# Rescheduling of the memory K/V projection inside the RWKV rounds: block order, delayed spill stores, and PE chunks split in two

A Trainium2 kernel in raw Bass, reviewed for correctness before it was run.

## The reference

~~~python
import jax, jax.numpy as jnp
from jax import lax
import numpy as np
D_MODEL = 2048
BATCH = 1
SEQ = 256
DEPTH = 1
MEM_LEN = 256
HEAD_DIM = 64
RWKV_WIDTH = D_MODEL // 2
RWKV_HEADS = RWKV_WIDTH // HEAD_DIM
DECAY_LORA = max(32, int(round(1.8 * RWKV_WIDTH ** 0.5 / 32)) * 32)
AAA_LORA = max(32, int(round(1.8 * RWKV_WIDTH ** 0.5 / 32)) * 32)
GATE_LORA = max(32, int(round(0.6 * RWKV_WIDTH ** 0.8 / 32)) * 32)
GN_EPS = 64e-5
SWA_WIDTH = D_MODEL - RWKV_WIDTH
SWA_Q_HEADS = SWA_WIDTH // HEAD_DIM
SWA_KV_HEADS = max(1, SWA_Q_HEADS // 8)
SWA_GROUP = SWA_Q_HEADS // SWA_KV_HEADS
WINDOW = 128
BLOCK = 128
ROPE_THETA = 10000.0
SHIFT_COLS = 3 * RWKV_WIDTH + DECAY_LORA + AAA_LORA + GATE_LORA
SWA_COLS = SWA_WIDTH + 2 * SWA_KV_HEADS * HEAD_DIM
IN_COLS = SHIFT_COLS + SWA_COLS
XATTN_HEADS = 4
XATTN_HEAD_DIM = D_MODEL // XATTN_HEADS
D_FF = ((8 * D_MODEL // 3 + 255) // 256) * 256
RMS_EPS = 1e-6
NEG_INF = -1e30
kernel_name = 'hymba_rwkv7_swa_sink_macaron_layer'
def _rmsnorm(x, g):
    xf = x.astype(jnp.float32)
    y = xf * lax.rsqrt(jnp.mean(xf * xf, axis=-1, keepdims=True) + RMS_EPS)
    return (y * g.astype(jnp.float32)).astype(x.dtype)
def _swiglu(h, w_gate, w_up, w_down):
    return (jax.nn.silu(h @ w_gate) * (h @ w_up)) @ w_down
def _rope(t, pos):
    hd = t.shape[-1]
    inv_freq = ROPE_THETA ** (-jnp.arange(0, hd, 2, dtype=jnp.float32) / hd)
    ang = pos[:, None] * inv_freq[None, :]
    cos = jnp.cos(ang)[None, :, None, :]
    sin = jnp.sin(ang)[None, :, None, :]
    tf = t.astype(jnp.float32)
    t1, t2 = tf[..., : hd // 2], tf[..., hd // 2:]
    return jnp.concatenate([t1 * cos - t2 * sin, t2 * cos + t1 * sin], axis=-1).astype(t.dtype)
def _rwkv7_time_mix(z, w0, decay_up, a0, aaa_up, gate_up, k_k, k_a, r_k, lnx_w, lnx_b):
    out_dtype = z.dtype
    f32 = jnp.float32
    z = z.astype(f32)
    B, T, _ = z.shape
    C, H, N = RWKV_WIDTH, RWKV_HEADS, HEAD_DIM
    cuts = [C, 2 * C, 3 * C, 3 * C + DECAY_LORA, 3 * C + DECAY_LORA + AAA_LORA]
    r, k, v, wd, ad, gd = jnp.split(z, cuts, axis=-1)
    w = -jax.nn.softplus(-(w0.astype(f32) + jnp.tanh(wd) @ decay_up.astype(f32))) - 0.5
    a = jax.nn.sigmoid(a0.astype(f32) + ad @ aaa_up.astype(f32))
    g = jax.nn.sigmoid(gd) @ gate_up.astype(f32)
    kk = (k * k_k.astype(f32)).reshape(B, T, H, N)
    kk = kk / jnp.maximum(jnp.sqrt(jnp.sum(kk * kk, axis=-1, keepdims=True)), 1e-12)
    k = k * (1.0 + (a - 1.0) * k_a.astype(f32))
    heads = lambda t: t.reshape(B, T, H, N)
    r_h, k_h, v_h, a_h = heads(r), heads(k), heads(v), heads(a)
    decay = jnp.exp(-jnp.exp(heads(w)))
    tm = lambda t: jnp.swapaxes(t, 0, 1)
    seq_in = (tm(r_h), tm(decay), tm(k_h), tm(v_h), tm(-kk), tm(kk * a_h))
    def step(S, inp):
        r_t, w_t, k_t, v_t, a_t, b_t = inp
        sa = jnp.einsum('bhij,bhj->bhi', S, a_t)
        S = S * w_t[:, :, None, :] + sa[..., None] * b_t[:, :, None, :] + v_t[..., None] * k_t[:, :, None, :]
        return S, jnp.einsum('bhij,bhj->bhi', S, r_t)
    S0 = jnp.zeros((B, H, N, N), f32)
    _, y = lax.scan(step, S0, seq_in)
    y = tm(y)
    mu = jnp.mean(y, axis=-1, keepdims=True)
    var = jnp.mean(jnp.square(y - mu), axis=-1, keepdims=True)
    y = (y - mu) * lax.rsqrt(var + GN_EPS) * lnx_w.astype(f32).reshape(H, N) + lnx_b.astype(f32).reshape(H, N)
    y = y + jnp.sum(r_h * k_h * r_k.astype(f32), axis=-1, keepdims=True) * v_h
    return (y.reshape(B, T, C) * g).astype(out_dtype)
def _swa_gqa_sinks(q, k, v, sinks):
    B, T, _, hd = q.shape
    nb = T // BLOCK
    qb = q.reshape(B, nb, BLOCK, SWA_KV_HEADS, SWA_GROUP, hd)
    def band(t):
        tb = t.reshape(B, nb, BLOCK, SWA_KV_HEADS, hd)
        prev = jnp.pad(tb[:, :-1], ((0, 0), (1, 0), (0, 0), (0, 0), (0, 0)))
        return jnp.concatenate([prev, tb], axis=2)
    kb, vb = band(k), band(v)
    s = jnp.einsum('bnqhgd,bnkhd->bnhgqk', qb, kb).astype(jnp.float32) * (hd ** -0.5)
    blk = jnp.arange(nb)[:, None]
    qpos = blk * BLOCK + jnp.arange(BLOCK)[None, :]
    kpos = (blk - 1) * BLOCK + jnp.arange(2 * BLOCK)[None, :]
    diff = qpos[:, :, None] - kpos[:, None, :]
    valid = (diff >= 0) & (diff < WINDOW) & (kpos[:, None, :] >= 0)
    s = jnp.where(valid[None, :, None, None], s, NEG_INF)
    sink = jnp.broadcast_to(sinks.astype(jnp.float32).reshape(SWA_KV_HEADS, SWA_GROUP)[None, None, :, :, None, None],
                            s.shape[:-1] + (1,))
    p = jax.nn.softmax(jnp.concatenate([s, sink], axis=-1), axis=-1)[..., :-1]
    o = jnp.einsum('bnhgqk,bnkhd->bnqhgd', p.astype(v.dtype), vb)
    return o.reshape(B, T, SWA_Q_HEADS * hd)
def _memory_cross_attn(h, mem_n, w_xq, w_xkv, w_xo):
    B, T, _ = h.shape
    M = mem_n.shape[1]
    q = (h @ w_xq).reshape(B, T, XATTN_HEADS, XATTN_HEAD_DIM)
    k, v = jnp.split(mem_n @ w_xkv, 2, axis=-1)
    k = k.reshape(B, M, XATTN_HEADS, XATTN_HEAD_DIM)
    v = v.reshape(B, M, XATTN_HEADS, XATTN_HEAD_DIM)
    s = jnp.einsum('bthd,bmhd->bhtm', q, k).astype(jnp.float32) * (XATTN_HEAD_DIM ** -0.5)
    p = jax.nn.softmax(s, axis=-1).astype(v.dtype)
    o = jnp.einsum('bhtm,bmhd->bthd', p, v).reshape(B, T, D_MODEL)
    return o @ w_xo
def setup_inputs(seed: int = 0) -> dict:
    key = jax.random.key(seed)
    ks = iter(jax.random.split(key, 40))
    f32 = jnp.float32
    L, D, C = DEPTH, D_MODEL, RWKV_WIDTH
    nrm = lambda shape, scale: jax.random.normal(next(ks), shape, f32) * scale
    uni = lambda shape, lo, hi: jax.random.uniform(next(ks), shape, f32, lo, hi)
    gain = lambda shape: 1.0 + nrm(shape, 0.02)
    return {
        'x': nrm((BATCH, SEQ, D), 1.0),
        'mem': nrm((BATCH, MEM_LEN, D), 1.0),
        'f1_norm': gain((L, D)),
        'f1_gate': nrm((L, D, D_FF), D ** -0.5),
        'f1_up': nrm((L, D, D_FF), D ** -0.5),
        'f1_down': nrm((L, D_FF, D), D_FF ** -0.5),
        'mix_norm': gain((L, D)),
        'w_in': nrm((L, D, IN_COLS), D ** -0.5),
        'b_in_attn': nrm((L, SWA_COLS), 0.02),
        'rw_mu': uni((L, SHIFT_COLS), 0.0, 1.0),
        'rw_w0': uni((L, C), -6.0, -1.0),
        'rw_decay_up': nrm((L, DECAY_LORA, C), 0.1),
        'rw_a0': nrm((L, C), 0.1),
        'rw_aaa_up': nrm((L, AAA_LORA, C), 0.5 * AAA_LORA ** -0.5),
        'rw_gate_up': nrm((L, GATE_LORA, C), GATE_LORA ** -0.5),
        'rw_k_k': 0.85 + nrm((L, C), 0.02),
        'rw_k_a': 1.0 + nrm((L, C), 0.02),
        'rw_r_k': nrm((L, RWKV_HEADS, HEAD_DIM), 0.1),
        'rw_lnx_w': gain((L, C)),
        'rw_lnx_b': nrm((L, C), 0.02),
        'attn_sinks': nrm((L, SWA_Q_HEADS), 0.5),
        'w_out': nrm((L, D, D), D ** -0.5),
        'b_out': nrm((L, D), 0.02),
        'xa_norm': gain((L, D)),
        'mem_norm': gain((L, D)),
        'w_xq': nrm((L, D, D), D ** -0.5),
        'w_xkv': nrm((L, D, 2 * D), D ** -0.5),
        'w_xo': nrm((L, D, D), D ** -0.5),
        'f2_norm': gain((L, D)),
        'f2_gate': nrm((L, D, D_FF), D ** -0.5),
        'f2_up': nrm((L, D, D_FF), D ** -0.5),
        'f2_down': nrm((L, D_FF, D), D_FF ** -0.5),
        'final_norm': gain((D,)),
    }
def reference(x, mem, f1_norm, f1_gate, f1_up, f1_down, mix_norm, w_in, b_in_attn, rw_mu, rw_w0,
              rw_decay_up, rw_a0, rw_aaa_up, rw_gate_up, rw_k_k, rw_k_a, rw_r_k, rw_lnx_w, rw_lnx_b,
              attn_sinks, w_out, b_out, xa_norm, mem_norm, w_xq, w_xkv, w_xo, f2_norm, f2_gate, f2_up,
              f2_down, final_norm):
    B, T, _ = x.shape
    pos = jnp.arange(T, dtype=jnp.float32)
    kv_w = SWA_KV_HEADS * HEAD_DIM
    for l in range(DEPTH):
        x = x + 0.5 * _swiglu(_rmsnorm(x, f1_norm[l]), f1_gate[l], f1_up[l], f1_down[l])
        h = _rmsnorm(x, mix_norm[l])
        proj = h @ w_in[l]
        zr = proj[..., :SHIFT_COLS]
        zr_prev = jnp.pad(zr[:, :-1], ((0, 0), (1, 0), (0, 0)))
        zr = zr + (zr_prev - zr) * rw_mu[l]
        za = proj[..., SHIFT_COLS:] + b_in_attn[l]
        q = za[..., :SWA_WIDTH].reshape(B, T, SWA_Q_HEADS, HEAD_DIM)
        k = za[..., SWA_WIDTH:SWA_WIDTH + kv_w].reshape(B, T, SWA_KV_HEADS, HEAD_DIM)
        v = za[..., SWA_WIDTH + kv_w:].reshape(B, T, SWA_KV_HEADS, HEAD_DIM)
        y_rwkv = _rwkv7_time_mix(zr, rw_w0[l], rw_decay_up[l], rw_a0[l], rw_aaa_up[l], rw_gate_up[l],
                                 rw_k_k[l], rw_k_a[l], rw_r_k[l], rw_lnx_w[l], rw_lnx_b[l])
        y_swa = _swa_gqa_sinks(_rope(q, pos), _rope(k, pos), v, attn_sinks[l])
        x = x + jnp.concatenate([y_rwkv, y_swa], axis=-1) @ w_out[l] + b_out[l]
        x = x + _memory_cross_attn(_rmsnorm(x, xa_norm[l]), _rmsnorm(mem, mem_norm[l]), w_xq[l], w_xkv[l], w_xo[l])
        x = x + 0.5 * _swiglu(_rmsnorm(x, f2_norm[l]), f2_gate[l], f2_up[l], f2_down[l])
    return _rmsnorm(x, final_norm)
_drawn_inputs = setup_inputs
def setup_inputs(seed=0):
    import zlib
    import numpy as np
    out = dict(_drawn_inputs(seed))
    spreads = {}
    factors = {'f1_norm': 5.645,
     'mix_norm': 3.973,
     'b_in_attn': 20.941,
     'rw_decay_up': 4.302,
     'rw_a0': 3.842,
     'rw_k_k': 64.0,
     'rw_k_a': 7.731,
     'rw_lnx_w': 64.0,
     'rw_lnx_b': 64.0,
     'attn_sinks': 57.808,
     'b_out': 24.528,
     'xa_norm': 8.0,
     'mem_norm': 8.0,
     'f2_norm': 33.575,
     'final_norm': 7.538}
    for name, (base, spread) in spreads.items():
        noise = np.random.default_rng([zlib.crc32(name.encode()), seed]).standard_normal(out[name].shape)
        drawn = base * np.exp(spread * noise) if base else spread * noise
        out[name] = __import__('jax').numpy.asarray(drawn.astype(out[name].dtype))
    for name, factor in factors.items():
        out[name] = (out[name] * factor).astype(out[name].dtype)
    return out
~~~

## The kernel before

This version passed the check below.

Parts that the change does not touch are left out, as marked.

~~~python
from contextlib import ExitStack
import numpy as np
import concourse.bass as bass
from concourse import mybir
F32 = mybir.dt.float32
F32R = mybir.dt.float32r
ALU = mybir.AluOpType
ACT = mybir.ActivationFunctionType
AX_X = mybir.AxisListType.X
P = 128
D = 2048
T = 256
KT = D // P
D_FF = 5632
FT = D_FF // P
RMS_EPS = 1e-6
GN_EPS = 64e-5
HD = 64
C = 1024
UN = C // P
LORA_COL = 3 * C
GATE_COL = LORA_COL + 128
TAIL_COL = GATE_COL + 32
Q_COL = GATE_COL + 160
KV_COL = Q_COL + 1024
L = 64
TC = T // L
LEVELS = [2, 4, 8, 16, 32]
DECAY = float(np.exp(-0.5))
COLS = 2 * P
KC = 4
CHUNK = KC * COLS
RING = 4
LEAD = 3
STEPS = D_FF // COLS
PARAMS = [("f1_norm", 16), ("mix_norm", 16), ("mem_norm", 16), ("xa_norm", 16), ("f2_norm", 16), ("final_norm", 16),
          ("b_out", 16), ("b_q", 8), ("b_kv", 2), ("mu", 24), ("mu_lora", 2), ("mu_tail", 1), ("w0", 8), ("a0", 8),
          ("k_k", 8), ("k_a", 8), ("r_k", 8), ("lnx_w", 8), ("lnx_b", 8), ("sinks", 16)]
PCOL = {}
for _n, _k in PARAMS:
    PCOL[_n] = sum(k for _, k in PARAMS[:len(PCOL)])
NPAR = sum(k for _, k in PARAMS)
SWA_CONSTS = [("swap", 128), ("select", 512), ("cos", 256), ("sin", 256), ("band", 384)]
RW_CONSTS = [("stack", 64), ("same_head", 128), ("pair", 128), ("level", 640), ("pair_t", 64), ("before_t", 64),
# ... lines 45 to 82 left out
class Weights:
# ... lines 84 to 89 left out
    def count(self, v):
        return sum(self.real[u] for u in range(v % RING, min(v + 1, len(self.real)), RING))
    def uses(self, v, i=0, per=0):
        n = self.count(v)
        if isinstance(i, int) and i == 0:
            return n
        return i * (self.count(v + per) - n) + n
    def missing(self, v):
        return v >= len(self.real) or not self.real[v]
class Blocks:
    def __init__(self):
        self.pair = []
    def add(self, pairs, times=1):
        first = len(self.pair)
        self.pair += list(pairs) * times
        return first
    def before(self, b, i=0, nb=0):
        n = sum(q == self.pair[b] for q in self.pair[:b])
        if isinstance(i, int) and i == 0:
            return n
        return i * (sum(q == self.pair[b] for q in self.pair[:b + nb]) - n) + n
class Own:
    def __init__(self, sem):
        self.sem, self.n, self.i, self.per = sem, 0, 0, 0
    def __call__(self, eng):
        self.n += 1
        eng.wait_ge(self.sem, self.i * self.per + self.n if self.per else self.n)
    def rounds(self, i, per):
        self.i, self.per, self.start = i, per, self.n
    def end(self, rounds):
        assert self.n == self.start + self.per, (self.n - self.start, self.per)
        self.n, self.per = self.start + rounds * self.per, 0
def build(nc, A, out):
    W, B = Weights(), Blocks()
# ... lines 124 to 126 left out
    V_Q, B_Q = W.add(full, 4), B.add([0, 1], 2)
    V_KV, B_KV = W.add(full), B.add([0])
    V_LORA, B_LORA = W.add(full), B.add([1])
    V_TAIL, B_TAIL = W.add([True, True, False, False]), B.add([0])
    V_RKV, B_RKV = W.add(full, 12), B.add([1, 0, 1], 4)
    V_MEM, B_MEM = W.add(full, 16), B.add([0, 1], 8)
    V_OUT, B_OUT = W.add(full, 8), B.add([0, 1], 4)
    V_XQ, B_XQ = W.add(full, 8), B.add([0, 1], 4)
    V_XO, B_XO = W.add(full, 8), B.add([0, 1], 4)
# ... lines 136 to 140 left out
    with ctx:
        def sb(name, shape, dt=F32):
            return ctx.enter_context(nc.sbuf_tensor(name, shape, dt))
        sems = {}
        def S(name):
            if name not in sems:
                sems[name] = ctx.enter_context(nc.semaphore(name))
            return sems[name]
        def need(eng, i, *names):
            for n in names:
                eng.wait_ge(S(n), i + 1)
        raw = sb("raw", [P, RING, CHUNK])
        parts = sb("parts", [P, RING, KC, 2, COLS], F32R)
        xs = sb("xs", [P, KT, 2, T], F32R)
        par = sb("par", [P, NPAR])
# ... lines 156 to 168 left out
        HS_AT = KT * T
        M_WORDS = 27632
        at = -(-nc.sbuf_base // 32) * 32
        M = sb("M", [P, M_WORDS])
# ... lines 173 to 188 left out
        WORK = cursor[0]
# ... lines 190 to 206 left out
        Y_SWA = cursor[0]
# ... lines 208 to 218 left out
        WL = small[:, 64:72]
# ... lines 220 to 244 left out
        KX = view(KT * T, KT, T)
        VX = view(2 * D, 2, D)
        QX = view(KT * T, KT, T)
        SX = view(1024, 4, T)
        PX = view(1024, 4, T)
# ... lines 250 to 252 left out
        acc = [ctx.enter_context(nc.psum_tensor(f"acc{p}", [P, 2, 2, T], F32)) for p in range(2)]
        mid = ctx.enter_context(nc.psum_tensor("mid", [P, 4, 512], F32))
        bank = [mid[:, n, :] for n in range(4)]
        b8 = [bk.rearrange("p (u t) -> p u t", t=L) for bk in bank]
        b4 = [bk.rearrange("p (u t) -> p u t", t=P) for bk in bank]
        b2 = [bk.rearrange("p (u t) -> p u t", t=T) for bk in bank]
        two = [mid[:, 2 * n:2 * n + 2, :].rearrange("p b (u t) -> p (b u) t", t=P) for n in range(2)]
        dram_x = nc.dram_tensor("spill_x", (D, T), F32, kind="Internal").ap().rearrange("(t p) n -> p t n", p=P)
        dram_k = nc.dram_tensor("spill_k", (D, T), F32, kind="Internal").ap().rearrange("(t p) n -> p t n", p=P)
        dram_v = nc.dram_tensor("spill_v", (T, D), F32, kind="Internal").ap().rearrange("(t p) n -> p t n", p=P)
        dram_q = nc.dram_tensor("spill_q", (C, T), F32, kind="Internal").ap().rearrange("(t p) n -> p t n", p=P)
        out_v = out.rearrange("(t p) n -> p t n", p=P)
        raw_landed = [S(f"raw_landed{s}") for s in range(RING)]
        high_ready = [S(f"high_ready{s}") for s in range(RING)]
        low_ready = [S(f"low_ready{s}") for s in range(RING)]
        parts_used = [S(f"parts_used{s}") for s in range(RING)]
        bank_free = [S(f"bank_free{p}") for p in range(2)]
        low_copied = S("low_copied")
        own = Own(S("dve_step"))
        kv_spilled = [S(f"kv_spilled{p}") for p in range(2)]
        block = ctx.enter_context(nc.Block())
        def mem_block(n, c):
            if isinstance(c, int) and c == TC - 1:
                n = (0, 1, 3, 4)[n]
            return n >= 3, 0 if n == 0 else (c * 2 + n if n < 3 else c * 2 + (n - 3) + 8)
        def pc(name, k=0):
            a = PCOL[name] + k
            return par[:, bass.ds(a, 1)] if not isinstance(a, int) else par[:, a:a + 1]
        def plain(eng):
            eng.sem_inc(S("passed"), 1)
        def per_unit(name):
            return par[:, PCOL[name]:PCOL[name] + UN].unsqueeze(2).to_broadcast([P, UN, L])
        def rc(name):
            a, b = rwc[name]
            return rwt[:, a:b]
        def sc_(name):
            a, b = swc[name]
            return swt[:, a:b]
        def is_first(i):
            return isinstance(i, int) and i == 0
        def load(sp, v, src, i=0, per=0):
            s, n = v % RING, W.uses(v, i, per)
            if W.count(v) > 1:
                sp.wait_ge(low_ready[s], n - 1)
                if not isinstance(i, int):
                    plain(sp)
            sp.dma_start(raw[:, s, :].rearrange("p (t n) -> p t n", n=src.shape[2]), src).then_inc(raw_landed[s], 16)
        def split_high(act, v, i=0, per=0):
            if W.missing(v):
                return
            s, n = v % RING, W.uses(v, i, per)
            act.wait_ge(raw_landed[s], 16 * n)
            if W.count(v) > 1:
                act.wait_ge(parts_used[s], n - 1)
            act.activation(parts[:, s, :, 0, :], raw[:, s, :].rearrange("p (t n) -> p t n", n=COLS), ACT.Copy)\
               .then_inc(high_ready[s], 1)
        def split_low(dve, v, i=0, per=0):
            if W.missing(v):
                return
            s = v % RING
            dve.wait_ge(high_ready[s], W.uses(v, i, per))
            dve.tensor_tensor(parts[:, s, :, 1, :], raw[:, s, :].rearrange("p (t n) -> p t n", n=COLS),
                              parts[:, s, :, 0, :].bitcast(F32), ALU.subtract).then_inc(low_ready[s], 1)
        def ahead(split, eng, v, chunks, i=0, per=0):
            for j in range(chunks):
                split(eng, v + j + LEAD, i, per)
        def chunk_products(pe, b, v, j, chunks, moving, ready=None, i=0, per=0, nb=0, by_token=False, first_tile=0,
                           order=None):
            p, s = B.pair[b], (v + j) % RING
            if j == 0:
                pe.wait_ge(bank_free[p], 1 + B.before(b, i, nb))
            if ready is not None:
                ready(pe, j)
            pe.wait_ge(low_ready[s], W.uses(v + j, i, per))
            for t in range(KC):
                k = j * KC + t
                at = first_tile + (order[j] if order else j) * KC + t
                first, last = k == 0, k == chunks * KC - 1
                for n in range(2):
                    if by_token:
                        pe.matmul(acc[p][:, n, :, :], moving[:, k, 0, n * P:(n + 1) * P], parts[:, s, t, :, :],
                                  start=first, stop=False, skip_group_check=True)
                        m = pe.matmul(acc[p][:, n, 1, :], moving[:, k, 1, n * P:(n + 1) * P], parts[:, s, t, 0, :],
                                      start=False, stop=last, skip_group_check=True)
                    else:
                        pe.matmul(acc[p][:, n, :, :], parts[:, s, t, 0, n * P:(n + 1) * P],
                                  moving[:, at, :, :], start=first, stop=False, skip_group_check=True)
                        m = pe.matmul(acc[p][:, n, 1, :], parts[:, s, t, 1, n * P:(n + 1) * P],
                                      moving[:, at, 0, :], start=False, stop=last, skip_group_check=True)
            m.then_inc(parts_used[s], 1)
        def products(pe, b, v, chunks, moving, ready=None, i=0, per=0, nb=0, **kw):
            for j in range(chunks):
                chunk_products(pe, b, v, j, chunks, moving, ready, i, per, nb, **kw)
        def copy_low(act, b, v_last, i=0, per=0):
            p = B.pair[b]
            act.wait_ge(parts_used[v_last % RING], W.uses(v_last, i, per))
            act.activation(low[:, p, :, :], acc[p][:, :, 1, :], ACT.Copy).then_inc(low_copied, 1)
        def add_low(dve, b, i=0, nb=0):
            p = B.pair[b]
            dve.wait_ge(low_copied, b + 1 + i * nb)
            dve.tensor_tensor(total[:, :, :], acc[p][:, :, 0, :], low[:, p, :, :], ALU.add).then_inc(bank_free[p], 1)
            dve.wait_ge(bank_free[p], 2 + B.before(b, i, nb))
        rb = rstd[:, :].unsqueeze(1).to_broadcast([P, 2, T])
        def fill_act(act, norm, gain, blk, src, fill):
            n = 8 * norm + blk
            for e in range(2):
                k = 2 * blk + e
                m = act.activation(xs[:, bass.ds(k, 1), 0, :], src[:, bass.ds(k, 1), :], ACT.Copy, scale=pc(gain, k))
# ... lines 361 to 371 left out
        def filled(fill):
            def ready(pe, j):
                pe.wait_ge(S("xs_ready"), 8 * fill + 2 * (j + 1))
            return ready
        def sum_squares(pool, norm):
            if norm:
# ... lines 378 to 386 left out
        def norm_pe(pe, norm):
            pe.wait_ge(S("sq_added"), 16 * norm + 17)
            to = bank[2 if norm == MEM else 0]
            if norm == MEM:
                for e in range(2):
# ... lines 392 to 399 left out
        def norm_dve(dve, norm):
            dve.wait_ge(S("ms_ready"), norm + 1)
            to = bank[2 if norm == MEM else 0]
            if norm == MEM:
                dve.tensor_scalar(small[:, 144:146], to[:, 256:258], RMS_EPS, None, ALU.add)
# ... lines 405 to 410 left out
        def b_step(b):
            base = B_UP1 if b < B_DOWN1 else B_UP2
            return (b - base) // 2 + 1
        def ffn_act(act, ffn, b0, v0, vend):
# ... lines 415 to 469 left out
        def hidden(ffn):
            def ready(pe, j):
                pe.wait_ge(S("hidden_split"), STEPS * ffn + 2 * (j + 1))
            return ready
        def resid_act(act, res, b, v_last, blk, norm, gain, fill, i=0, per=0):
            copy_low(act, b, v_last, i, per)
            act.wait_ge(S("x_updated"), 8 * res + blk + 1)
            plain(act)
            if fill is None:
                act.wait_ge(S("sq_added"), 2 * (8 * norm + blk) + 1)
                plain(act)
                act.activation(sq[:, :, :], x[:, bass.ds(2 * blk, 2), :], ACT.Square).then_inc(S("sq_ready"), 1)
            else:
                fill_act(act, norm, gain, blk, x, fill)
        def resid_dve(dve, res, b, blk, gain, fill, half, bias=None, i=0, nb=0):
            add_low(dve, b, i, nb)
            xx = x[:, bass.ds(2 * blk, 2), :]
            if bias:
                for e in range(2):
                    xe = x[:, bass.ds(2 * blk + e, 1), :]
                    m = dve.scalar_tensor_tensor(xe, total[:, e:e + 1, :], pc(bias, 2 * blk + e), xe, ALU.add, ALU.add)
            else:
                m = dve.scalar_tensor_tensor(xx, total[:, :, :], half, xx, ALU.mult, ALU.add)
            m.then_inc(S("x_updated"), 1)
            dve.wait_ge(S("x_updated"), 8 * res + blk + 1)
            if fill is not None:
                fill_dve(dve, gain, blk, x, fill)
        @block.sync
        def _(sp):
            def cols(name):
                return A[name].rearrange("(t p) n -> p t n", p=P)
            def piece(w, j, c0):
                return w[:, KC * j:KC * (j + 1), c0:c0 + COLS] if isinstance(c0, int) else \
                    w[:, KC * j:KC * (j + 1), bass.ds(c0, COLS)]
            def ffn(v_up, v_down, pre):
                wg, wu, wd = cols(pre + "_gate"), cols(pre + "_up"), cols(pre + "_down")
# ... lines 506 to 510 left out
                with sp.Fori(0, 8) as i:
                    for j in range(11):
                        load(sp, v_down + j, piece(wd, j, i * COLS), i, 12)
            def square(v, name, c0=0, order=(0, 1, 2, 3)):
                w = cols(name)
                with sp.Fori(0, 8) as i:
                    for j in range(4):
                        load(sp, v + j, piece(w, order[j], i * COLS + c0), i, 4)
            ffn(V_UP1, V_DOWN1, "f1")
            win = cols("w_in")
# ... lines 521 to 536 left out
            for j in range(4):
                load(sp, V_MEM + j, piece(wkv, j, 0))
            with sp.Fori(0, TC - 1) as c:
                for m in range(1, 5):
                    for j in range(4):
                        load(sp, V_MEM + 4 * m + j, piece(wkv, j, mem_block(m, c)[1] * COLS), c, 16)
            for m in range(1, 4):
                for j in range(4):
                    load(sp, V_MEM + 4 * m + j, piece(wkv, j, mem_block(m, TC - 1)[1] * COLS), TC - 1, 16)
            square(V_OUT, "w_out", 0, (2, 3, 0, 1))
            square(V_XQ, "w_xq")
# ... lines 548 to 554 left out
        def _(pool):
            pool.memset(small[:, 140:141], 0.0).then_inc(bank_free[0], 1)
            pool.memset(small[:, 141:142], 0.0).then_inc(bank_free[1], 1)
            pool.memset(small[:, 142:143], 0.0).then_inc(S("sq_added"), 1)
            pool.memset(ones[:, :], 1.0 / D).then_inc(S("ones_ready"), 1)
# ... lines 560 to 578 left out
            def masks(c):
# ... lines 580 to 584 left out
                for n in range(5):
# ... lines 586 to 588 left out
                    pool.tensor_tensor(Am, Araw, rwt[:, a:a + P].unsqueeze(1).to_broadcast([P, UN, P]), ALU.mult)\
                        .then_inc(S("Am"), 1)
            with pool.Fori(0, TC - 1) as c:
                masks(c)
            masks(TC - 1)
            pool.dma_start(y_swa, dram_q).then_inc(S("y_back"), 16)
            pool.wait_ge(S("P_done"), 5 * TC)
            pool.memset(gup[0:96, 1, :], 0.0).then_inc(S("gup_cleared"), 1)
            pool.dma_start(gup[:, 0, :], A["rw_gate_up"][0:128, :]).then_inc(S("gup_landed"), 16)
            pool.dma_start(gup[96:128, 1, :], A["rw_gate_up"][128:160, :]).then_inc(S("gup_landed"), 16)
            need(pool, TC - 1, "U_done")
            pool.dma_start(x[:, 0:8, :], dram_x[:, 0:8, :]).then_inc(S("x_back"), 16)
            need(pool, 3, "gate_done")
# ... lines 602 to 609 left out
            sum_squares(pool, FINAL)
        def rkv_chunk(eng, kind, i, j):
            v, b = V_RKV, B_RKV + j // 4
            if kind == "pe":
                chunk_products(eng, b, v + j - j % 4, j % 4, 4, xs, None, i, 12, 3)
            elif kind == "act":
                split_high(eng, v + j + LEAD, i, 12)
                if j % 4 == 3:
                    copy_low(eng, b, v + j, i, 12)
            else:
                split_low(eng, v + j + LEAD, i, 12)
                if j % 4 == 3:
                    add_low(eng, b, i, 3)
                    n = j // 4
                    shift_in(eng)
                    for e in range(2):
                        k = i * 6 + 2 * n + e
                        m = eng.scalar_tensor_tensor(rkv[:, bass.ds(k, 1), :], up[:, e:e + 1, :], pc("mu", k),
                                                     shifted[:, e:e + 1, 1:257], ALU.mult, ALU.add)
                    m.then_inc(S("rkv_ready"), 1)
        def shift_in(dve):
            dve.tensor_tensor(shifted[:, :, 1:257], total[:, :, :], rb, ALU.mult).then_inc(S("dve_step"), 1)
            own(dve)
            dve.tensor_tensor(up[:, :, :], shifted[:, :, 0:256], shifted[:, :, 1:257], ALU.subtract)\
               .then_inc(S("dve_step"), 1)
            own(dve)
        def mem_chunk(eng, kind, c, m, j):
            v, b, by_token = V_MEM + 4 * m, B_MEM + m, mem_block(m, c)[0]
            odd_one = m % 2
            if kind == "pe":
                chunk_products(eng, b, v, j, 4, xs, filled(FILL_MEM) if m == 0 else None, c, 16, 4,
                               by_token=by_token)
            elif kind == "act":
                split_high(eng, v + j + LEAD, c, 16)
                if j == 3:
                    copy_low(eng, b, v + 3, c, 16)
            else:
                split_low(eng, v + j + LEAD, c, 16)
                if j == 3:
                    add_low(eng, b, c, 4)
                    eng.wait_ge(kv_spilled[odd_one], c * 32 + 16 * (m // 2 + 1))
                    by = rcol[:, :].unsqueeze(2).to_broadcast([P, 2, T]) if by_token else rb
                    eng.tensor_tensor((gate, up)[odd_one][:, :, :], total[:, :, :], by, ALU.mult)\
                       .then_inc(S("kv_out"), 1)
        def mem_store(act, c, m):
            by_token, col = mem_block(m, c)
            act.wait_ge(S("kv_out"), c * 4 + m + 1)
            if by_token:
                dst = dram_v[:, :, bass.ds((col - 8) * COLS, COLS)]
            else:
                dst = dram_k[:, bass.ds(col * 2, 2), :]
            act.dma_start(dst, (gate, up)[m % 2][:, :, :]).then_inc(kv_spilled[m % 2], 16)
        XSCALE = float(D // 4) ** -0.5
        xmax, xneg, xsum, xrec = (small[:, 112 + 4 * n:116 + 4 * n] for n in range(4))
        mx, negm, es, sums, rden = (small[:, 72 + 8 * n:80 + 8 * n] for n in range(5))
        def halves(eng, dst, src, name, mask=None, scale=None):
            for h in range(2):
                rows, co = slice(h * HD, h * HD + HD), slice(h * L, h * L + L)
                if mask is not None:
                    m = eng.tensor_tensor(dst[rows, :, co], src[rows, :, :],
                                          mask[rows, :].unsqueeze(1).to_broadcast([HD, UN, L]), ALU.mult)
                elif scale is not None:
                    m = eng.tensor_tensor(dst[rows, :, co], src[rows, :, :], scale[rows, :, :], ALU.mult)
                elif eng is nc.scalar:
                    m = eng.activation(dst[rows, :, co], src[rows, :, :], ACT.Copy)
                else:
                    m = eng.tensor_copy(dst[rows, :, co], src[rows, :, :])
            if name:
                m.then_inc(S(name), 1)
# ... lines 679 to 683 left out
        def _(act):
# ... lines 685 to 746 left out
            def prepare(n, step):
                if step == 0:
                    ts = bass.ds(n * L, L)
                    if not isinstance(n, int):
                        plain(act)
                    act.activation(tzc, lora[:, 0, ts], ACT.Copy).then_inc(S("tz_copied"), 1)
# ... lines 753 to 769 left out
                    act.activation(dst, src, ACT.Copy).then_inc(S(("A_ready", "BT_ready", "KT_ready", "Vc_ready")[part]), 1)
            def scaled_blocks(n):
                need(act, n, "a_scaled")
                ts = bass.ds(n * L, L)
                halves(act, Abd, rhs[:, :, 0:64], None)
                halves(act, Pm, rkv[:, 16:24, ts], "Abd_ready")
            def solve(c, more):
                for n in range(5):
                    act.wait_ge(S("P_done"), c * 5 + n + 1)
                    act.activation(Pm, two[0], ACT.Copy).then_inc(S("P_ready"), 1)
                    if more and n < 3:
                        prepare(c + 1, n)
                    mem(c, n)
            def mem(c, *js):
                for j in js:
                    if isinstance(c, int) and j >= 12:
                        continue
                    mem_chunk(act, "act", c, 1 + j // 4, j % 4)
                    if j % 4 == 3:
                        mem_store(act, c, 1 + j // 4)
            act.wait_ge(S("rw_tables"), 48)
            act.wait_ge(S("rw_cleared"), 8)
            act.wait_ge(S("y_spilled"), 16)
            act.wait_ge(S("mem_landed"), 16)
            for step in range(4):
                fill_act(act, MEM, "mem_norm", 2 * step, x, FILL_MEM)
                fill_act(act, MEM, "mem_norm", 2 * step + 1, x, FILL_MEM)
                if step < 3:
                    prepare(0, step)
                    mem_chunk(act, "act", 0, 0, step)
            norm_act(act, MEM)
            scaled_blocks(0)
            mem_chunk(act, "act", 0, 0, 3)
            mem_store(act, 0, 0)
            turn(0, 0, 1, 2, 3)
            def round_(c, more):
                solve(c, more)
                need(act, c, "R_done")
                act.activation(Rc, b8[0], ACT.Copy).then_inc(S("R_ready"), 1)
                mem(c, 5)
                need(act, c, "U_done")
                act.activation(Uc, b8[1], ACT.Copy).then_inc(S("U_ready"), 1)
                mem(c, 6)
                need(act, c, "y_done")
                act.activation(cum, b8[2], ACT.Copy).then_inc(S("y_copied"), 1)
                mem(c, 7)
                need(act, c, "S_new")
                halves(act, Sbd, Sc, None)
                need(act, c, "y_centred")
                act.activation(t2, t1, ACT.Square).then_inc(S("y_sq"), 1)
                mem(c, 8)
                need(act, c, "y_var")
                act.activation(t2, t2, ACT.Sqrt).then_inc(S("y_root"), 1)
                if more:
                    scaled_blocks(c + 1)
                    mem(c, 9, 10)
                    for part in range(4):
                        turn(c + 1, part)
                        mem(c, 11 + part)
                    mem(c, 15)
                else:
                    mem(c, 9, 10, 11)
            with act.Fori(0, TC - 1) as c:
                round_(c, True)
            round_(TC - 1, False)
            act.wait_ge(S("y_back"), 16)
            for g in range(2):
                act.activation(hs[:, YT0 + 8 + 4 * g:YT0 + 12 + 4 * g, 0, :], y_swa[:, 4 * g:4 * g + 4, :], ACT.Copy)\
                   .then_inc(S("y_high"), 1)
            for g in range(4):
                act.wait_ge(S("y_gated"), g + 1)
                act.activation(hs[:, YT0 + 2 * g:YT0 + 2 * g + 2, 0, :], rkv[:, 2 * g:2 * g + 2, :], ACT.Copy)\
                   .then_inc(S("y_high"), 1)
            with act.Fori(0, 4) as i:
                for u in range(2):
                    ahead(split_high, act, V_OUT + 4 * u, 4, i, 8)
                    resid_act(act, 1, B_OUT + u, V_OUT + 4 * u + 3, 2 * i + u, XA, "xa_norm", FILL_XA, i, 8)
            ahead(split_high, act, V_XQ, 4)
            norm_act(act, XA)
            copy_low(act, B_XQ, V_XQ + 3)
            with act.Fori(0, 3) as i:
                for u in range(1, 3):
                    ahead(split_high, act, V_XQ + 4 * u, 4, i, 8)
                    copy_low(act, B_XQ + u, V_XQ + 4 * u + 3, i, 8)
# ... lines 854 to 890 left out
        def _(dve):
# ... lines 892 to 994 left out
            def mem(c, *js):
                for j in js:
                    if not (isinstance(c, int) and j >= 12):
                        mem_chunk(dve, "dve", c, 1 + j // 4, j % 4)
            def prepare(n, step):
                ts = bass.ds(n * L, L)
# ... lines 1001 to 1069 left out
            def round_(c, more):
# ... lines 1071 to 1094 left out
                if more:
# ... lines 1096 to 1100 left out
                    mem(c, 11, 12)
                else:
                    mem(c, 9, 10, 11)
                    for g in range(2):
# ... lines 1105 to 1127 left out
            for step in range(4):
# ... lines 1129 to 1131 left out
                if step < 3:
                    mem_chunk(dve, "dve", 0, 0, step)
            prepare(0, 4)
            norm_dve(dve, MEM)
            scale_a(0)
            scale_b(0)
            mem_chunk(dve, "dve", 0, 0, 3)
            dve.memset(Yi, 0.0).then_inc(S("Y_cleared"), 1)
            need(dve, 0, "Y_cleared")
            take_b(0)
            take_k(0)
            take_v(0)
            with dve.Fori(0, TC - 1) as c:
                own.rounds(c, 11)
                round_(c, True)
            own.end(TC - 1)
            round_(TC - 1, False)
            for g in range(4):
                need(dve, g, "gate_done")
# ... lines 1151 to 1222 left out
        def _(pe):
# ... lines 1224 to 1246 left out
            for t in range(KT):
                if t == 0:
                    pe.wait_ge(bank_free[0], 1 + B.before(B_TAIL))
                if t % 8 == 0:
                    pe.wait_ge(low_ready[(V_TAIL + t // 8) % RING], W.uses(V_TAIL + t // 8))
                s, a, c0 = (V_TAIL + t // 8) % RING, t % 8 // 2, t % 2 * P
                pe.matmul(acc[0][:, 0, :, :], parts[:, s, a, 0, c0:c0 + P], xs[:, t, :, :],
# ... lines 1254 to 1256 left out
                if t % 8 == 7:
                    m.then_inc(parts_used[s], 1)
            need(pe, 3, "q_in")
            need(pe, 0, "kpad_ready")
            need(pe, 0, "vpad_ready")
            with pe.Fori(0, 4) as i:
# ... lines 1263 to 1283 left out
                for e in range(2):
                    for q in range(2):
                        terms = [(0, o, 0) for o in range(2)] if q == 0 else \
                            [(blk, o, 1 + blk) for o in range(2) for blk in range(2)]
                        for n, (blk, o, piece) in enumerate(terms):
# ... lines 1289 to 1296 left out
            def mem(c, *js):
                for j in js:
                    if not (isinstance(c, int) and j >= 12):
                        mem_chunk(pe, "pe", c, 1 + j // 4, j % 4)
            def units(dst, lhs, rh, name):
                for u in range(UN):
# ... lines 1303 to 1332 left out
                for u in range(UN):
                    m = pe.transpose(two[0][:, u, :], Kh[:, u, :], ident[:, :])
                m.then_inc(S("K_turned"), 1)
            def turn_v(n):
                need(pe, n, "BT_ready")
                units(lambda u: b8[2][:, u, :], lambda u: Pm[:, u, :], lambda u: rc("stack"), "V_turned")
            def solve(c, more):
                need(pe, c, "KT_ready", "Vc_ready", "Y_init")
                for n, b in enumerate(LEVELS):
                    pe.wait_ge(S("Am"), c * 5 + n + 1)
                    if n:
                        pe.wait_ge(S("Y_level"), c * 5 + n)
                        pe.wait_ge(S("X_level"), c * 4 + n)
                    if more and n == 1:
                        need(pe, c + 1, "z_a")
                    if more and n == 2:
                        need(pe, c + 1, "kk_norm")
                    units(lambda u: two[0][:, u, :], lambda u: Am[:, u, :], lambda u: Yi[:, u, :], "P_done")
                    mem(c, n)
                    pe.wait_ge(S("P_ready"), c * 5 + n + 1)
                    units(lambda u: b8[2][:, u, :], lambda u: Xi[:, u, :], lambda u: odd(Pm[:, u, :], b, 1), "Y_more")
                    if n < 4:
                        units(lambda u: b8[3][:, u, :], lambda u: Pm[:, u, :], lambda u: odd(Xi[:, u, :], b, 0),
                              "X_more")
                    if more:
                        prepare(c + 1, n)
            def round_(c, more):
                solve(c, more)
                for u in range(UN):
                    pe.matmul(b8[0][:, u, :], Abd[:, u, :], Sc[:, u, :], start=True, stop=False, skip_group_check=True)
                    m = pe.matmul(b8[0][:, u, :], AakT[:, u, :], Vc[:, u, :], start=False, stop=True,
                                  skip_group_check=True)
                m.then_inc(S("R_done"), 1)
                mem(c, 5)
                need(pe, c, "R_ready")
                pe.wait_ge(S("Y_level"), c * 5 + 5)
                units(lambda u: b8[1][:, u, :], lambda u: Yi[:, u, :], lambda u: Rc[:, u, :], "U_done")
                mem(c, 6)
                need(pe, c, "Ubd_ready")
                for u in range(UN):
                    pe.matmul(b8[2][:, u, :], Sbd[:, u, :], rhs[:, u, 64:128], start=True, stop=False,
                              skip_group_check=True)
                    pe.matmul(b8[2][:, u, :], Vbd[:, u, :], ArkT[:, u, :], start=False, stop=False,
                              skip_group_check=True)
                    m = pe.matmul(b8[2][:, u, :], Ubd[:, u, :], ArbT[:, u, :], start=False, stop=True,
# ... lines 1378 to 1392 left out
                if more:
# ... lines 1394 to 1406 left out
                    mem(c, 15)
                else:
                    mem(c, 9, 10, 11)
            prepare(0, 0)
            mem_chunk(pe, "pe", 0, 0, 0)
            need(pe, 0, "z_a")
            prepare(0, 1)
            mem_chunk(pe, "pe", 0, 0, 1)
            mem_chunk(pe, "pe", 0, 0, 2)
            norm_pe(pe, MEM)
            need(pe, 0, "kk_norm")
            prod_b(0)
            prod_k(0)
            mem_chunk(pe, "pe", 0, 0, 3)
            prod_a(0)
            turn_b(0)
            turn_k(0)
            turn_v(0)
            with pe.Fori(0, TC - 1) as c:
                round_(c, True)
            round_(TC - 1, False)
            pe.wait_ge(S("gup_landed"), 32)
            need(pe, 0, "gup_cleared")
            need(pe, TC - 1, "bonus", "y_var")
            for g in range(4):
                for e in range(2):
# ... lines 1433 to 1440 left out
            with pe.Fori(0, 4) as i:
                for u in range(2):
                    products(pe, B_OUT + u, V_OUT + 4 * u, 4, hs, mixed, i, 8, 2, first_tile=YT0, order=(2, 3, 0, 1))
            products(pe, B_XQ, V_XQ, 4, xs, filled(FILL_XA))
            norm_pe(pe, XA)
# ... lines 1446 to 1492 left out
def kernel(**inputs):
# ... lines 1494 to 1500 left out
    def dram(name, a):
        arrays[name] = _np.ascontiguousarray(a)
        A[name] = nc.dram_tensor(name, a.shape, _mybir.dt.from_np(a.dtype), kind="ExternalInput").ap()
    def tiles(a):
        return a.reshape(-1, P).T
    mu = f["rw_mu"][0]
    columns_of = {
        "b_out": tiles(f["b_out"][0]), "b_q": tiles(f["b_in_attn"][0, :1024]), "b_kv": tiles(f["b_in_attn"][0, 1024:]),
        "mu": tiles(mu[:3 * C]), "mu_lora": tiles(mu[LORA_COL:LORA_COL + 256]),
        "mu_tail": tiles(mu[TAIL_COL:TAIL_COL + P]), "w0": tiles(f["rw_w0"][0]), "a0": tiles(f["rw_a0"][0]),
        "k_k": tiles(f["rw_k_k"][0]), "k_a": tiles(f["rw_k_a"][0]), "r_k": tiles(f["rw_r_k"][0]),
        "lnx_w": tiles(f["rw_lnx_w"][0]), "lnx_b": tiles(f["rw_lnx_b"][0]),
        "sinks": _np.broadcast_to(f["attn_sinks"][0], (P, 16)), "final_norm": tiles(f["final_norm"]),
    }
    for n in ("f1_norm", "mix_norm", "mem_norm", "xa_norm", "f2_norm"):
        columns_of[n] = tiles(f[n][0])
    dram("params", _np.concatenate([columns_of[n] for n, _ in PARAMS], axis=1))
    dram("swa_consts", swa_consts())
# ... lines 1519 to 1525 left out
    out = nc.dram_tensor("out_t", (D, T), _mybir.dt.float32, kind="ExternalOutput").ap()
# ... lines 1527 to 1530 left out
~~~

## The change

The memory key/value projection fills gaps in the RWKV chunk loop. The change gives every round the same block order (two V blocks, then two K blocks, of which the last round has one) and issues each spill store, except the last one, two chunks later, so that for these stores ScalarE no longer stops for VectorE right after `copy_low`. It also splits each PE chunk inside `solve` into two halves of `KC // 2` tiles. One half covers the wait for `P_ready`, and the other covers the wait for the next level's inputs.

~~~diff
--- before.py
+++ after.py
@@ -271,11 +271,9 @@
         own = Own(S("dve_step"))
         kv_spilled = [S(f"kv_spilled{p}") for p in range(2)]
         block = ctx.enter_context(nc.Block())
         def mem_block(n, c):
-            if isinstance(c, int) and c == TC - 1:
-                n = (0, 1, 3, 4)[n]
-            return n >= 3, 0 if n == 0 else (c * 2 + n if n < 3 else c * 2 + (n - 3) + 8)
+            return n in (1, 2), (c * 2, c * 2 + 8, c * 2 + 9, c * 2 + 1, c * 2 + 2)[n]
         def pc(name, k=0):
             a = PCOL[name] + k
             return par[:, bass.ds(a, 1)] if not isinstance(a, int) else par[:, a:a + 1]
         def plain(eng):
@@ -316,16 +314,17 @@
         def ahead(split, eng, v, chunks, i=0, per=0):
             for j in range(chunks):
                 split(eng, v + j + LEAD, i, per)
         def chunk_products(pe, b, v, j, chunks, moving, ready=None, i=0, per=0, nb=0, by_token=False, first_tile=0,
-                           order=None):
+                           order=None, tiles=range(KC)):
             p, s = B.pair[b], (v + j) % RING
-            if j == 0:
-                pe.wait_ge(bank_free[p], 1 + B.before(b, i, nb))
-            if ready is not None:
-                ready(pe, j)
-            pe.wait_ge(low_ready[s], W.uses(v + j, i, per))
-            for t in range(KC):
+            if tiles[0] == 0:
+                if j == 0:
+                    pe.wait_ge(bank_free[p], 1 + B.before(b, i, nb))
+                if ready is not None:
+                    ready(pe, j)
+                pe.wait_ge(low_ready[s], W.uses(v + j, i, per))
+            for t in tiles:
                 k = j * KC + t
                 at = first_tile + (order[j] if order else j) * KC + t
                 first, last = k == 0, k == chunks * KC - 1
                 for n in range(2):
@@ -338,9 +337,10 @@
                         pe.matmul(acc[p][:, n, :, :], parts[:, s, t, 0, n * P:(n + 1) * P],
                                   moving[:, at, :, :], start=first, stop=False, skip_group_check=True)
                         m = pe.matmul(acc[p][:, n, 1, :], parts[:, s, t, 1, n * P:(n + 1) * P],
                                       moving[:, at, 0, :], start=False, stop=last, skip_group_check=True)
-            m.then_inc(parts_used[s], 1)
+            if tiles[-1] == KC - 1:
+                m.then_inc(parts_used[s], 1)
         def products(pe, b, v, chunks, moving, ready=None, i=0, per=0, nb=0, **kw):
             for j in range(chunks):
                 chunk_products(pe, b, v, j, chunks, moving, ready, i, per, nb, **kw)
         def copy_low(act, b, v_last, i=0, per=0):
@@ -632,14 +632,14 @@
             own(dve)
             dve.tensor_tensor(up[:, :, :], shifted[:, :, 0:256], shifted[:, :, 1:257], ALU.subtract)\
                .then_inc(S("dve_step"), 1)
             own(dve)
-        def mem_chunk(eng, kind, c, m, j):
+        def mem_chunk(eng, kind, c, m, j, tiles=range(KC)):
             v, b, by_token = V_MEM + 4 * m, B_MEM + m, mem_block(m, c)[0]
             odd_one = m % 2
             if kind == "pe":
                 chunk_products(eng, b, v, j, 4, xs, filled(FILL_MEM) if m == 0 else None, c, 16, 4,
-                               by_token=by_token)
+                               by_token=by_token, tiles=tiles)
             elif kind == "act":
                 split_high(eng, v + j + LEAD, c, 16)
                 if j == 3:
                     copy_low(eng, b, v + 3, c, 16)
@@ -784,10 +784,10 @@
                 for j in js:
                     if isinstance(c, int) and j >= 12:
                         continue
                     mem_chunk(act, "act", c, 1 + j // 4, j % 4)
-                    if j % 4 == 3:
-                        mem_store(act, c, 1 + j // 4)
+                    if j % 4 == 1:
+                        mem_store(act, c, j // 4)
             act.wait_ge(S("rw_tables"), 48)
             act.wait_ge(S("rw_cleared"), 8)
             act.wait_ge(S("y_spilled"), 16)
             act.wait_ge(S("mem_landed"), 16)
@@ -799,9 +799,8 @@
                     mem_chunk(act, "act", 0, 0, step)
             norm_act(act, MEM)
             scaled_blocks(0)
             mem_chunk(act, "act", 0, 0, 3)
-            mem_store(act, 0, 0)
             turn(0, 0, 1, 2, 3)
             def round_(c, more):
                 solve(c, more)
                 need(act, c, "R_done")
@@ -831,8 +830,9 @@
                     mem(c, 9, 10, 11)
             with act.Fori(0, TC - 1) as c:
                 round_(c, True)
             round_(TC - 1, False)
+            mem_store(act, TC - 1, 3)
             act.wait_ge(S("y_back"), 16)
             for g in range(2):
                 act.activation(hs[:, YT0 + 8 + 4 * g:YT0 + 12 + 4 * g, 0, :], y_swa[:, 4 * g:4 * g + 4, :], ACT.Copy)\
                    .then_inc(S("y_high"), 1)
@@ -1347,16 +1347,17 @@
                         need(pe, c + 1, "z_a")
                     if more and n == 2:
                         need(pe, c + 1, "kk_norm")
                     units(lambda u: two[0][:, u, :], lambda u: Am[:, u, :], lambda u: Yi[:, u, :], "P_done")
-                    mem(c, n)
+                    mem_chunk(pe, "pe", c, 1 + n // 4, n % 4, range(0, KC // 2))
                     pe.wait_ge(S("P_ready"), c * 5 + n + 1)
                     units(lambda u: b8[2][:, u, :], lambda u: Xi[:, u, :], lambda u: odd(Pm[:, u, :], b, 1), "Y_more")
                     if n < 4:
                         units(lambda u: b8[3][:, u, :], lambda u: Pm[:, u, :], lambda u: odd(Xi[:, u, :], b, 0),
                               "X_more")
                     if more:
                         prepare(c + 1, n)
+                    mem_chunk(pe, "pe", c, 1 + n // 4, n % 4, range(KC // 2, KC))
             def round_(c, more):
                 solve(c, more)
                 for u in range(UN):
                     pe.matmul(b8[0][:, u, :], Abd[:, u, :], Sc[:, u, :], start=True, stop=False, skip_group_check=True)
~~~

## The check

The check is the build for the chip, then a run in the instruction-level simulator with its race detector on. The run must end, and the outputs must be finite and agree with the reference within bounds. The ways it can end:

A. it passes
B. a data race: two accesses to the same memory (SBUF, PSUM or DRAM) that nothing orders, a PSUM bank conflict among them
C. a semaphore race: a wait that different increments can meet, or an increment or clear that is not ordered with a wait and can change what the wait sees
D. deadlock or hang: instructions wait on each other for ever, whether the build finds the cycle, the simulator stops, or the run times out
E. NaN or inf turns up in an output or on the way
F. wrong values: finite, but they differ from the reference by more than the check allows
G. a read of memory that was never written or still holds another tile's data, or an access out of bounds
H. the build refuses the kernel: no space, an operand or instruction that the hardware rules do not allow, or a check of the builder such as low-precision accumulation
I. the chip stops the program with an error

## The review, before the run

**Block map.** The new tuple gives m=0 → `c*2`, m=1,2 → `c*2+8`, `c*2+9` by token, and m=3,4 → `c*2+1`, `c*2+2`.
- V columns are 8,9 / 10,11 / 12,13 / 14,15 over c=0..3.
- K columns are 0, then 1,2 / 3,4 / 5,6, then 7 from m=3 of the last round.
- All 16 blocks occur once. SP's loads of m=1 to m=4, the `by_token` flag and the store destination all use this one function; the prologue's load has `piece(wkv, j, 0)`.

**Delayed store.** `if j % 4 == 1: mem_store(act, c, j // 4)` stores block m-1 during block m.
- At j=1 it is called with m=0. For c>0 that must be the previous round's m=4.
- Columns agree: `c*2` equals `(c-1)*2+2`. Both use `gate`, since 0 and 4 are even. The wait `c*4+0+1` equals `(c-1)*4+4+1`.
- The last block is stored by `mem_store(act, TC - 1, 3)` with `kv_out` ≥ 16. This is the same place in ACT's stream as before, because `mem(c, 9, 10, 11)` ended the round.

**gate/up reuse.** DVE waits `c * 32 + 16 * (m // 2 + 1)` on `kv_spilled[m % 2]` before it overwrites.
- Both semaphores need a 16 before the first store; it comes from code not shown and is unchanged.
- Parity 0: m=0 makes 32 (needed by m=2), m=2 makes 48 (needed by m=4), m=4 makes 64 (needed by m=2 of c=1, 32+32).
- Parity 1: m=1 makes 32 (needed by m=3), m=3 makes 48 (needed by m=1 of c=1).
- Last round: m=3 needs 128 = 16+7·16. Two stores are never in flight on one semaphore.

**Deadlock through stores.** DVE's block m needs store m-2. ACT issues that store at chunk 1 of block m-1, before `copy_low` of block m, which DVE already awaits. ACT's wait on `kv_out` only moves later, so no cycle appears.

**Split PE chunk.** The first half takes the `bank_free` and `low_ready` waits; the second half follows in program order. `parts_used` moves to the last matmul of the second half, still one increment per chunk.
- `first` and `last` still come from k, so each acc bank has one start. The matmuls between the halves write `mid` banks.
- `split_high` in ACT's `mem(c, n+1)` waits for chunk n. ACT is then already past `P_done` of level n+1, which PE issues after the second half.
- At n=3, `copy_low` needs the second half, which lies behind `P_ready`(3), `Y_more`, `X_more` and `prepare(c+1, 3)`. ACT gives `P_ready`(3) before `mem(c, 3)`. The prologue calls PE's `prepare` only for steps 0 and 1, so step 3 should be empty.

**Ordering lost with the early `kv_out` waits.** ACT formerly ended a round behind DVE's `mem(c,15)`; now it reaches that wait in iteration 1 of the next round.
- In iteration 0 ACT writes `Pm` after `P_done`. The shown step-0 code then writes `tzc`, and `split_high` has its own waits. PE reads `Pm` and precedes `P_done`.
- Iteration 1 lies behind `Y_level`, so behind DVE's new round.
- `t2` is behind `y_centred`, and `Sbd` behind `S_new`. In the prologue, `turn` should follow PE products that need DVE's scaled inputs.

**rstd and rcol.** `rcol` is first used earlier, at `mem(0,3)`, after `norm_dve(dve, MEM)`. `add_low`'s own `bank_free` wait is met by a later DVE instruction. `rstd` is read until `mem(3,11)`; the next norm is XA, after `w_out`.

**Python.** `tiles[0]` and `tiles[-1]` work on ranges. The five index expressions in `c` are as simple as before. Store destinations keep the same dynamic forms.

**Least trust.** The waits in front of the reload of `dram_k` and `dram_v` are not shown. K column 7 is now the last store on `kv_spilled[1]`. A reload of K that waited for only 128 there, instead of the full 144, would now race with it. The totals themselves are unchanged, so a full wait stays right. Some hidden write-after-read that leaned on the old `kv_out` wait comes second.

A 83%, B 8%, C 1%, D 3%, E 0.5%, F 2%, G 1%, H 1%, I 0.5%

Forecast: A

## The result

The version passed the check.

## Which parts matter

Each of these was run through the same check:

- the change without its part at lines 275 to 277 (from `if isinstance(c, int) and c == TC - 1:`) of the kernel before: produced NaN or inf ("NonfiniteError: spill_v has 196608 nan elements, 37.5%")

## Why

The riskiest place is the delayed store. `if j % 4 == 1: mem_store(act, c, j // 4)` is traced once in the loop body, so its call with m=0 must describe two things. For c=0 it is the block of the prologue, and for c>0 it is block m=4 of the round before.

The new tuple makes both true. `c*2` with c=0 is column 0, which SP loads with `piece(wkv, j, 0)`. For c>0, `c*2` equals `(c-1)*2+2`, the entry of m=4. Both are K blocks, so `by_token` agrees, and both sit in `gate` because 0 and 4 are even. The wait `c * 4 + m + 1` agrees too.

The run without the map part decides this. Under the old map, m=0 is always `False, 0`, while m=4 in rounds c=0, 1, 2 is a V block with column 9, 11, 13. The delayed store would send those three to K column 0 of `dram_k`. Columns 8, 10, 12 (m=3) and 14, 15 (last round) still reach `dram_v`. Three blocks of 128 × 2 × 256 = 65536 elements are 196608, or 3/8 of 256 × 2048. The tool reported exactly "196608 nan elements, 37.5%" in `spill_v`. That K column 0 is also overwritten follows from the code; the message does not report it.

Reuse of `gate` and `up` stays ordered by DVE's wait `c * 32 + 16 * (m // 2 + 1)`. On parity 0 the stores of m=0, 2, 4 raise the count from 16 to 32, 48, 64, and m=2 of the next round asks for 64. On parity 1, m=1 and m=3 give 32 and 48, and the next m=1 asks for 48. DVE needs the store of block m-2. ACT issues it at chunk 1 of block m-1, ahead of the `copy_low` of block m that DVE awaits first, so no cycle forms. Had the delay been long enough to put the store behind that `copy_low`, DVE could wait for a store that ACT reaches only later (not run); one whole block more would still leave it ahead, at chunk 1 of block m.

All sixteen stores are still issued. The sixteenth moved out of the loop rule: j=13 does not occur in the last round, so `mem_store(act, TC - 1, 3)` after `round_` supplies K column 7. Without it that block would stay unwritten (not run).

The split PE chunk keeps its counts. `bank_free` and `low_ready` are awaited only with `tiles[0] == 0`, and `parts_used` rises only with `tiles[-1] == KC - 1`, once per chunk. Two increments would let ACT's `copy_low` at n=3 pass before the second half is done (not run). `first` and `last` come from the absolute `k`, so the second half does not restart the accumulation, and the printed matmuls between the halves write `mid`, not `acc`; the body of PE's `prepare`, which is also called there, is not shown.

At n=3 the `copy_low` of ACT waits for the second half on PE, which stands behind PE's wait for `P_ready`. In ACT's code the copy that raises `P_ready` stands before `mem(c, n)`, so PE is released first.

`rcol` is now first needed at chunk 3 of round 0, in block m=1. `norm_dve(dve, MEM)` is earlier in DVE's stream, and DVE's wait on `bank_free` in `add_low` lies between them.

In the looped rounds ACT now waits for DVE's last `kv_out` of a round only in the next round. That no hidden access relied on the old wait rests on the pass with the race detector on. No run isolates the split of the PE chunk or the later store, and nothing shown says whether either saves time.

## On a chip

The pass says nothing about whether the split chunks and later stores save time on a chip; nothing shown bears on that. On one point the stores look sound there: the Trainium skill's page "DMA: Bandwidth & Descriptors" warns against two DMAs in flight on one semaphore, and by the code each `kv_spilled` semaphore has at most one, since DVE awaits the earlier store before it refills that buffer.

## The review in hindsight

The forecast was right. The step that decided it is "At j=1 it is called with m=0. For c>0 that must be the previous round's m=4", followed by the check of column, buffer and wait value. The run with the map part left out fails at precisely that identity.

Two small flaws remain. The bullet compares columns, buffers and wait values but does not itself say that `by_token` must agree as well (the block map above it gives the flag for each m), though by the code that flag sent V blocks to `dram_k` in the failing run. The sentence "`add_low`'s own `bank_free` wait is met by a later DVE instruction" is badly put. The wait is met by the `tensor_tensor` just before it, which comes after `norm_dve`, so in the printed code this wait stands between `norm_dve` and the use of `rcol`. As written it could be read as a hang.

The claim that PE's `prepare` is empty for step 3 was an inference and was marked as one. The pass agrees that nothing there blocks.

## What to carry to other kernels

When a store is moved across a loop's back edge, one traced instruction serves the prologue's block and the previous trip's last block; check that destination, layout flag, staging buffer and wait value agree for both. Here the index map had to change together with the store, and leaving the old map in place left exactly the three displaced blocks unwritten. Multiply the number of lost blocks by the block size: a match with the NaN count supports the suspected cause, though it does not prove it.
